# A change to a kernel

A Trainium2 kernel in raw Bass. Each change is traced through the code before it is run; then its result is given, and at the end why.

## The inputs

From the reference program:

~~~python
D_MODEL = 1024
BATCH = 1
SEQ = 256
DEPTH = 2
HEAD_DIM = 64
ATTN_Q_HEADS = 8
ATTN_KV_HEADS = 2
ATTN_GROUP = ATTN_Q_HEADS // ATTN_KV_HEADS
ATTN_WIDTH = ATTN_Q_HEADS * HEAD_DIM
ATTN_KV_WIDTH = ATTN_KV_HEADS * HEAD_DIM
WINDOW = 128
ATTN_BLOCK = 128
RWKV_HEADS = 8
RWKV_WIDTH = RWKV_HEADS * HEAD_DIM
DECAY_LORA = 64
ICLR_LORA = 64
GATE_LORA = 128
RWKV_SIZES = (RWKV_WIDTH, RWKV_WIDTH, RWKV_WIDTH, DECAY_LORA, ICLR_LORA, GATE_LORA)
RWKV_COLS = sum(RWKV_SIZES)
RWKV_LN_EPS = 64e-5
RET_HEADS = 8
RET_WIDTH = RET_HEADS * HEAD_DIM
RET_CHUNK = 128
ROPE_BASE = 10000.0
N_BRANCH = 3
IN_SIZES = (ATTN_WIDTH, ATTN_KV_WIDTH, ATTN_KV_WIDTH, RWKV_COLS,
            RET_WIDTH, RET_WIDTH, RET_WIDTH, RET_WIDTH, N_BRANCH * D_MODEL)
IN_WIDTH = sum(IN_SIZES)
D_FF = -((-8 * D_MODEL) // (3 * 256)) * 256
NORM_EPS = 1e-6
DEPTH_2 = 1
MIX_WIDTH = D_MODEL
MLSTM_WIDTH = MIX_WIDTH // 2
MLSTM_HEADS = 4
MLSTM_HEAD_DIM = MLSTM_WIDTH // MLSTM_HEADS
MLSTM_CHUNK = 128
def setup_inputs(seed=0):
    out = dict(first_inputs(seed))
    for name, value in second_inputs(seed + 1).items():
        if name != "x":
            out[name + "_2"] = value
    return out
def setup_inputs(seed=0):
    import zlib
    import numpy as np
    out = dict(_drawn_inputs(seed))
    spreads = {}
    factors = {'attn_q_norm_g': 8.0,
     'attn_k_norm_g': 8.0,
     'attn_sinks': 29.424,
     'rwkv_w2': 8.0,
     'rwkv_k_k': 7.343,
     'rwkv_k_a': 4.51,
     'rwkv_lnx_g': 4.644,
     'rwkv_lnx_b': 4.991,
     'b_ada_2': 2.696,
     'g_mix_2': 5.49,
     'conv_qk_b_2': 34.292,
     'mlstm_norm_g_2': 8.0,
     'conv_hy_b_2': 3.012,
     'hy_freq_2': 5.851,
     'hyena_norm_g_2': 8.0,
     'g_ffn_2': 5.645,
     'g_final_2': 8.007}
    for name, (base, spread) in spreads.items():
        noise = np.random.default_rng([zlib.crc32(name.encode()), seed]).standard_normal(out[name].shape)
        drawn = base * np.exp(spread * noise) if base else spread * noise
        out[name] = jnp.asarray(drawn.astype(out[name].dtype))
    for name, factor in factors.items():
        out[name] = (out[name] * factor).astype(out[name].dtype)
    return out
~~~

## The kernel

This version passes the check below. Parts that the changes do not touch are left out, as marked.

~~~python
import math
from contextlib import ExitStack
import numpy as np
import concourse.bass as bass
import concourse.mybir as mybir
from concourse.alu_op_type import AluOpType as ALU
F32 = mybir.dt.float32
U32 = mybir.dt.uint32
F32R = mybir.dt.float32r
ACT = mybir.ActivationFunctionType
AX = mybir.AxisListType.X
P = 128
T = 256
TT = T // P
D = 1024
KD = D // P
# ... lines 17 to 19 left out
HB = HEADS * HD // P
# ... lines 21 to 29 left out
B_AK, B_AV, B_R, B_K, B_V, B_LORA, B_GD, B_AQ, B_RQ, B_RK, B_RV, B_RG, B_GATE = (
    0, 1, 2, 6, 10, 14, 15, 16, 20, 24, 28, 32, 36)
RW_BLOCKS = 14
# ... lines 33 to 37 left out
LAYER_SLOTS, TWO_SLOTS, EXPERT_SLOTS = 45, 12, 12
START, TWO_BLOCKS = RING, 20
N_PROJ, N_ADA, N_MIX, N_OUT, N_FFN, N_DOWN = 30, 6, 12, 4, 22, 8
# ... lines 41 to 43 left out
Q_OUT = N_PROJ + N_ADA + 1 + N_MIX
Q_FFN = Q_OUT + N_OUT
Q_DOWN = Q_FFN + N_FFN
LAYER_BLOCKS = Q_DOWN + N_DOWN
S_ADA, S_MIX, S_OUT, S_FFN, S_DOWN = [15, 16, 17, 18, 20, 21], [19, 22, 23], 24, 26, 37
SLOT_DONE = [0] * LAYER_SLOTS
for _n in range(15):
    SLOT_DONE[_n] = 2 * _n + 2
for _s, _q in list(zip(S_ADA, Q_ADA)) + [(_s, _q[-1]) for _s, _q in zip(S_MIX, Q_MIX)]:
    SLOT_DONE[_s] = _q + 1
for _n in range(N_OUT // 2):
    SLOT_DONE[S_OUT + _n] = Q_OUT + 2 * _n + 2
for _n in range(N_FFN // 2):
# ... lines 57 to 63 stand in the diff
BASE_LEVEL, LEVELS = 5, 7
BLOCK = 1 << BASE_LEVEL
GROUPS = 2 * TT
SPLIT_A = 8
SPLIT = list(range(SPLIT_A)) + list(range(S_OUT, LAYER_SLOTS))
C_ID, C_ONES, C_BD, C_PERM, C_DUP, C_COS, C_SIN = 0, 128, 256, 384, 512, 768, 1024
C_LVL = 1280
C_GRAM = C_LVL + (LEVELS - BASE_LEVEL) * P
# ... lines 72 to 75 left out
C_N = C_HALF + 2
PL_G1, PL_G2, PL_QN, PL_KN, PL_MU, PL_W0, PL_A0, PL_KK, PL_KA, PL_RK, PL_LG, PL_LB, PL_SINK = (
    0, 8, 16, 17, 18, 32, 36, 40, 44, 48, 52, 56, 60)
PL_N = PL_SINK + 16
# ... lines 80 to 88 left out
def layer_constants():
# ... lines 90 to 103 left out
    for n in range(BASE_LEVEL, LEVELS):
        m = 1 << n
        at = C_LVL + (n - BASE_LEVEL) * P
        c[:, at:at + P] = (p // (2 * m) == f // (2 * m)) & (p // m % 2 == 0) & (f // m % 2 == 1)
# ... lines 108 to 154 left out
def pack_second(a):
    rows = lambda v: np.concatenate([v, np.zeros((P - v.shape[0],) + v.shape[1:], v.dtype)], axis=0)
    b = a["b_in_2"][0]
    bias = np.concatenate([b[:2048], b[2064:]])
    parts = [columns(a["g_mix_2"][0]), columns(a["g_ffn_2"][0]), columns(a["g_final_2"]), columns(bias),
# ... lines 160 to 164 left out
def build(nc, io):
    ctx = ExitStack()
    with ctx:
# ... lines 168 to 179 left out
        con = sb("con", [P, C_N])
        par = sb("par", [P, PL_N])
        lora = sb("lora", [P, 1024])
        proj = sb("proj", [P, 60, T])
# ... lines 184 to 189 left out
        bias = sb("bias", [P, 4])
# ... lines 191 to 226 left out
        GT, Y = w_(7168, HB, T), w_(8192, HB, T)
        GM = w_(9216, HEADS, 3 * P)
        SHIFT = w_(0, RW_BLOCKS, T)
# ... lines 230 to 242 left out
        XU_H, XU_L = rounded("xu_h", "tri", 0, [KD, T]), rounded("xu_l", "tri", KD * T, [KD, T])
        high_a, high_f = rounded("high_a", "proj", 28 * T, [2, SLOT]), rounded("high_f", "work", 8192, [2, SLOT])
        ring_low = rounded("ring_low", "ring", 0, [RING, SLOT])
        XH_A, XL_A = rounded("xh_a", "work", 9216, [KD, T]), rounded("xl_a", "work", 11264, [KD, T])
        XH_F, hT_low = rounded("xh_f", "work", 3072, [KD, T]), rounded("hT_low", "hT", 0, [KD, T])
        HID_H, HID_low = rounded("hid_h", "proj", 28 * T, [FB, T]), rounded("hid_low", "proj", 0, [FB, T])
        def width(n):
            return FB * P if n >= S_DOWN else SLOT
# ... lines 251 to 258 left out
        block_done = sem("block_done")
        const_loaded, par_loaded = sem("const_loaded"), sem("par_loaded")
        x_loaded, lora_loaded, con_loaded = sem("x_loaded"), sem("lora_loaded"), sem("con_loaded")
# ... lines 262 to 265 left out
        act_taken, dve_taken, silu_ready = sem("act_taken"), sem("dve_taken"), sem("silu_ready")
        high_ready, low_dve, low_pool, vec_order = sem("high_ready"), sem("low_dve"), sem("low_pool"), sem("vec_order")
# ... lines 268 to 278 left out
        layer_sems = range(z_ready.num, oc_ready.num + 1)
        assert sorted(s.num for s in L.values()) == list(layer_sems)
        def done(l, q):
            return START + LAYER_BLOCKS * l + q + 1
# ... lines 283 to 361 left out
        def second_sync(sp, load, by_rows):
            for n in range(TWO_SLOTS):
                if n < RING:
                    sp.wait_ge(block_done, BASE2 - (RING - 1 - n))
                else:
                    m = n - RING + 1
                    sp.wait_ge(block_done, BASE2 + (2 * m if m <= 8 else 16 + m - 8))
                s = n % RING
                if n < 8:
                    at, cols = IN2_ORDER[n]
# ... lines 372 to 374 left out
            sp.wait_ge(block_done, BASE2 + TWO_BLOCKS)
            with sp.Fori(0, EXPERTS) as e:
                for n in range(EXPERT_SLOTS):
                    sp.wait_ge(expert_slots, EXPERT_SLOTS * e + EXPERT_SLOTS + n - RING_E + 1)
                    sp.sem_inc(slot_freed, 1)
# ... lines 380 to 387 left out
            sp.wait_ge(h2_ready, 3)
            sp.dma_start(io["yT"].rearrange("(k p) t -> p k t", p=P), hT[:, :, :]).then_inc(out_done, 16)
            sp.wait_ge(out_done, 16)
        def second_pool(pool):
            pool.wait_ge(layer_go, LAYERS)
        def second_tensor(pe):
# ... lines 394 to 404 left out
            def product(q, weight, moving, kn, n_blocks=2, m=P, hyena_at=None):
# ... lines 406 to 415 left out
                mm.then_inc(block_done, 1)
# ... lines 417 to 457 left out
            def mlstm():
# ... lines 459 to 466 left out
                for d in range(2):
                    for t in range(TT):
                        at = 4 * (2 * d + t)
# ... lines 470 to 561 left out
            def experts():
# ... lines 563 to 568 left out
                pe.sem_inc(scattered, 1)
# ... lines 570 to 606 left out
            pe.sem_inc(expert_slots, EXPERT_SLOTS)
# ... lines 608 to 611 left out
        def second_scalar(act):
            na = nc.scalar
            def root(n):
                act.wait_ge(ss2, n)
                na.activation(STD2, PS[:, 2, 0:T], ACT.Sqrt, bias=epsc, scale=1.0 / D).then_inc(std2, 1)
            def four_roots(n):
                act.wait_ge(r_ss, n)
                na.activation(E2F.rearrange("p a b -> p (a b)"), banks(2, 2), ACT.Sqrt, bias=epsc, scale=1.0 / P).then_inc(r_std, 1)
            act.wait_ge(par_loaded, 16 * LAYERS)
            act.wait_ge(lora_loaded, 16 * LAYERS)
            act.dma_start(c2, io["constants_2"]).then_inc(two_loaded, 16)
            act.dma_start(wrt, io["router"]).then_inc(two_loaded, 16)
            act.dma_start(hyw1, io["hy_w1_2"][0]).then_inc(two_loaded, 16)
            act.dma_start(hyw2, io["hy_w2_2"][0]).then_inc(two_loaded, 16)
            act.dma_start(HYW3[0:64, :], io["hy_w3_2"][0]).then_inc(two_loaded, 16)
            act.dma_start(DELTA, io["hy_deltas_2"].partition_broadcast(P).rearrange("p o n -> p (o n)")).then_inc(two_loaded, 16)
            def proj_out(lo, hi):
                for q in range(lo, hi):
                    act.wait_ge(block_done, BASE2 + q + 1)
                    at = IN2_BLOCKS[q // 2]
                    for b in range(2):
                        if at is None:
                            n = 2 * (q % 2) + b
                            ins = na.activation(G4[0:H2, n, :], PS[0:H2, q % 2, T * b:T * (b + 1)], ACT.Identity,
                                                bias=p2[0:H2, P2_BG + n:P2_BG + n + 1])
                        else:
                            n = at + 2 * (q % 2) + b
                            ins = na.activation(proj[:, n, :], PS[:, q % 2, T * b:T * (b + 1)], ACT.Sigmoid if at == 12 else ACT.Identity,
                                                bias=p2[:, P2_BIN + n:P2_BIN + n + 1])
                    ins.then_inc(act2, 1)
# ... lines 642 to 647 left out
            def filter_spectra(lo, hi):
                for i in range(lo, hi):
                    o, s, kt = i // 4, i // 2 % 2, i % 2
                    act.wait_ge(kf_ready, i + 1)
                    na.activation(KF[:, kt, o, s, :], PS[:, 4 + i % 4, :], ACT.Copy).then_inc(kf_out, 1)
# ... lines 653 to 670 left out
            na.activation(LF[0:H2], LF[0:H2], ACT.Ln, bias=onec[0:H2, :]).then_inc(ln_rows, 1)
            act.wait_ge(m_tr, 1)
            for t in range(TT):
                na.activation(VT2[:, t, :], PS[:, 6 + t, :], ACT.Copy).then_inc(m_out, 1)
            proj_out(8, 9)
            act.wait_ge(m_tr, 2)
            na.activation(small[:, 0:16], PS[:, 5, 0:16], ACT.Copy).then_inc(m_out, 1)
            act.wait_ge(rows_ready, 2)
            na.activation(EMR[0:H2], EMR[0:H2], ACT.Exp, scale=-1.0).then_inc(em_rows, 1)
            for h in range(H2):
                act.wait_ge(m_em, h + 1)
                na.activation(EMS.rearrange("p a b -> p (a b)"), PS[:, 4, :], ACT.Copy).then_inc(m_emo, 1)
# ... lines 683 to 685 left out
            for o in range(2):
                act.wait_ge(z_tr, o + 1)
                for t in range(TT):
                    na.activation(ZTOK[:, t, :], PS[:, 6 + t, :], ACT.Copy).then_inc(z_out, 1)
# ... lines 690 to 693 left out
            for i in range(4):
                t, g = i // 2, i % 2
                act.wait_ge(tok2, i + 1)
                na.activation(tok_high[:, t, 512 * g:512 * (g + 1)], PS[:, 4 + i, :], ACT.Copy).then_inc(tok2_out, 1)
# ... lines 698 to 700 left out
            na.activation(IG.rearrange("p a b -> p (a b)"), PS[:, 2, 0:32], ACT.Copy).then_inc(ix_out, 1)
            for k in range(KD):
                act.wait_ge(xs_psum, k + 1)
                na.activation(XS[:, :, k, :], banks(4 + k % 4, 1, EXPERTS, CAP), ACT.Copy).then_inc(xs_out, 1)
            with act.Fori(0, EXPERTS) as e:
# ... lines 706 to 708 left out
                na.activation(HTE, PS[:, 4, :], ACT.Copy).then_inc(ht_out, 1)
            root(3)
        def second_vector(dve):
            nv = nc.vector
            count = [0]
            def link(ins):
                count[0] += 1
                ins.then_inc(vec2, 1)
                dve.wait_ge(vec2, count[0])
# ... lines 718 to 862 left out
            def low_tokens(lo, hi):
                for i in range(lo, hi):
                    t, c = i // 2, slice(512 * (i % 2), 512 * (i % 2) + 512)
                    dve.wait_ge(tok2_out, i + 1)
                    nv.tensor_tensor(tok_low[:, t, c], PS[:, 4 + i, :], tok_high[:, t, c].bitcast(F32), ALU.subtract).then_inc(tok2_low, 1)
            def route():
# ... lines 869 to 873 left out
                nv.tensor_tensor(LOG, lg, wide(m), ALU.subtract).then_inc(rt_max, 1)
# ... lines 875 to 927 left out
            for n in range(4):
                dve.wait_ge(block_done, BASE2 + 16 + n + 1)
# ... lines 930 to 946 left out
        def _(sp):
            def load(slot, pieces):
                for dst, src in pieces:
                    sp.dma_start(dst, src).then_inc(ring_full[slot], 16)
# ... lines 951 to 957 left out
            for l in range(LAYERS):
                for n in range(LAYER_SLOTS):
                    if n >= RING:
                        sp.wait_ge(block_done, START + LAYER_BLOCKS * l + SLOT_DONE[n - RING])
                    else:
                        sp.wait_ge(block_done, START + LAYER_BLOCKS * l - (RING - 1 - n))
                    sp.sem_inc(slot_freed, 1)
                    s = n % RING
                    if n in S_ADA:
# ... lines 967 to 972 stand in the diff
                        by_rows(io["w_out"][l][:, 512 * (n - S_OUT):512 * (n - S_OUT + 1)], s, 512)
                    elif n < S_DOWN:
                        c = 256 * (n - S_FFN)
                        load(s, [(ring[:, s, 2048 * g:2048 * (g + 1)].rearrange("p (k n) -> p k n", n=256),
                                  io[("w_ffn_gate", "w_ffn_up")[g]][l][:, c:c + 256].rearrange("(k p) n -> p k n", p=P))
                                 for g in range(2)])
                    else:
                        c = P * (n - S_DOWN)
                        by_rows(io["w_ffn_down"][l][:, c:c + P], s, P)
            second_sync(sp, load, by_rows)
        @block.gpsimd
        def _(pool):
            pool.memset(bias[:, 0:1], EPS).then_inc(bias_set, 1)
            pool.memset(bias[:, 1:2], LNX_EPS).then_inc(bias_set, 1)
            pool.memset(bias[:, 2:3], 1.0).then_inc(bias_set, 1)
            def low_parts(l, lo, hi):
                for j in range(lo, hi):
                    n = SPLIT[j]
                    c = slice(width(n) // 2, width(n))
                    w = ring[:, n % RING, c]
# ... lines 993 to 1004 stand in the diff
                low_parts(l, 5, SPLIT_A)
                pool.wait_ge(oa_out, 3)
                pool.memset(w_(9216, 3072), 0.0).then_inc(gm_zero, 1)
                cos = con[:, C_COS:C_COS + T].unsqueeze(1).broadcast_to([P, HB, T])
                for n, at in enumerate((B_RQ, B_RK)):
                    x = proj[:, at:at + HB, :]
                    pool.wait_ge(rot_ready, n + 1)
# ... lines 1012 to 1014 left out
                low_parts(l, SPLIT_A, SPLIT_A + 2)
                pool.wait_ge(layer_fin, 3 * (l + 1))
                pool.sem_clear(layer_sems)
                pool.sem_inc(layer_go, 1)
                low_parts(l, SPLIT_A + 2, len(SPLIT))
            second_pool(pool)
        @block.tensor
        def _(pe):
            nt = nc.tensor
            def taken(l, q):
                if q >= 2:
                    pe.wait_ge(act_taken if BY_ACT[q - 2] else dve_taken, taken_at(l, q - 2))
                elif l:
                    pe.wait_ge(dve_taken, taken_at(l - 1, LAYER_BLOCKS + q - 2))
            def ada(l, n):
# ... lines 1030 to 1036 left out
                mm.then_inc(block_done, 1)
            def ada_columns(l):
                taken(l, Q_COLS)
                pe.wait_ge(dve_taken, taken_at(l, Q_ADA[-1]))
                for b in range(4):
                    mm = nt.matmul(PS[:, bank(l, Q_COLS), N_ADA * b:N_ADA * (b + 1)], mod_rows[:, P * b:P * (b + 1)], con[:, C_SEL:C_SEL + N_ADA],
                                   start=True, stop=True)
                mm.then_inc(block_done, 1)
            def product(l, q, weight, moving, kn, n_blocks=2):
# ... lines 1046 to 1049 left out
                mm.then_inc(block_done, 1)
            def first_product(l, i, q, n, weight):
                j = SPLIT.index(n)
                m = 2 * l + i
                h, w = high(n), ring_low[:, n % RING, :]
                pe.wait_ge(high_ready, len(SPLIT) * l + j + 1)
                taken(l, q)
                for b in range(2):
                    out = PS[:, bank(l, q), T * b:T * (b + 1)]
                    for k in range(KD):
# ... lines 1060 to 1062 left out
                        nt.matmul(out, h[:, c:c + P], XU_H[:, k, :], start=(k == 0), stop=False)
                    if b == 0:
                        if m == 0:
                            pe.wait_ge(con_loaded, 16)
                        norm_sums(m, 0, KD)
                        pe.wait_ge(xu_low, KD * (m + 1))
                    for k in range(KD):
                        c = weight(b, k)
# ... lines 1071 to 1077 stand in the diff
                mm.then_inc(block_done, 1)
# ... lines 1079 to 1085 stand in the diff
                    out = PS[:, bank(l, q), T * b:T * (b + 1)]
                    for k in range(kn):
                        c = weight(b, k)
                        nt.matmul(out, h[:, c:c + P], high_x[:, k, :], start=(k == 0), stop=False)
                        nt.matmul(out, w[:, c:c + P], high_x[:, k, :], start=False, stop=False)
                    if b == 0 and low_at is not None:
                        pe.wait_ge(h_ready, low_at)
                    for k in range(kn):
                        c = weight(b, k)
                        mm = nt.matmul(out, h[:, c:c + P], low_x[:, k, :], start=False, stop=(k == kn - 1))
                mm.then_inc(block_done, 1)
# ... lines 1097 to 1105 left out
                    s, half = q // 2 % RING, q % 2
                    if half == 0:
                        pe.wait_ge(ring_full[s], full(l, q // 2))
                    product(l, q, lambda b, k: ring[:, s, 512 * k + P * (2 * half + b):512 * k + P * (2 * half + b + 1)],
                            lambda k: hT[:, k, :], KD)
            def split_project(l, lo, hi):
                for q in range(lo, hi):
# ... lines 1113 to 1124 stand in the diff
                mm.then_inc(signal, 1)
            def lora_products():
                pe.wait_ge(lora_in, 2)
                for b in range(HB):
                    mm = nt.matmul(PS[:, 2 + b // 2, T * (b % 2):T * (b % 2 + 1)], lora[0:64, P * b:P * (b + 1)],
                                   proj[0:64, B_LORA, :], start=True, stop=True)
                mm.then_inc(lora_done, 1)
                for b in range(HB):
                    mm = nt.matmul(PS[:, 4 + b // 2, T * (b % 2):T * (b % 2 + 1)], lora[64:128, P * b:P * (b + 1)],
                                   proj[64:128, B_LORA, :], start=True, stop=True)
# ... lines 1135 to 1139 left out
            def rwkv_prep():
# ... lines 1141 to 1144 left out
                for t in range(TT):
                    for b in range(HB):
                        mm = nt.transpose(PS[:, 4 + t, P * b:P * (b + 1)], proj[:, B_V + b, P * t:P * (t + 1)], ident)
# ... lines 1148 to 1176 left out
            def rwkv_grams(t):
                cols = slice(P * t, P * (t + 1))
# ... lines 1179 to 1253 left out
            def attention(l):
# ... lines 1255 to 1270 left out
                for r, (t, heads) in enumerate(ROUNDS):
# ... lines 1272 to 1274 left out
                    for n, h in enumerate(heads):
                        at = n * w
# ... lines 1277 to 1329 left out
            def mix(l, br, lo, hi):
                src, at, ready = ((proj, B_AQ, oa_out), (Y, 0, ob_ready), (proj, B_RQ, oc_ready))[br]
# ... lines 1332 to 1335 left out
                for i in range(lo, hi):
                    product(l, Q_MIX[br][i], lambda b, k: ring[:, s, D * k + P * (2 * i + b):D * k + P * (2 * i + b + 1)],
                            lambda k: src[:, at + k, :], HB)
            def out(l):
                pe.wait_ge(h_ready, 6 * l + 3)
                for n in range(2):
                    for i in range(2):
                        split_product(l, Q_OUT + 2 * n + i, S_OUT + n, lambda b, k: 512 * k + P * (2 * i + b), XH_F, hT_low, KD)
            def ffn(l):
                for n in range(N_FFN // 2):
                    for g in range(2):
                        q, w = Q_FFN + 2 * n + g, lambda b, k: 2048 * g + 256 * k + P * b
                        if n + g == 0:
                            first_product(l, 1, q, S_FFN, w)
                        elif n == 0:
                            split_product(l, q, S_FFN, w, XU_H, XU_L, KD)
                        else:
                            if n == 1 and g == 0:
                                pe.wait_ge(h_ready, 6 * l + 4)
                            split_product(l, q, S_FFN + n, w, XH_F, hT_low, KD, low_at=6 * l + 5 if n == 1 and g == 0 else None)
                pe.wait_ge(h_ready, 6 * l + 6)
                for n in range(N_DOWN):
                    split_product(l, Q_DOWN + n, S_DOWN + n, lambda b, k: P * k, HID_H, HID_low, FB, 1)
            pe.sem_inc(block_done, START)
            for l in range(LAYERS):
# ... lines 1361 to 1385 left out
                pe.sem_inc(layer_fin, 1)
                out(l)
                ffn(l)
            pe.wait_ge(dve_taken, taken_at(LAYERS - 1, LAYER_BLOCKS - 1))
# ... lines 1390 to 1392 left out
        def _(act):
            na = nc.scalar
            def proj_out(l, lo, hi):
                for q in range(lo, hi):
                    act.wait_ge(block_done, done(l, q))
                    f = ACT.Copy
                    if 2 * q >= B_GATE:
                        f = ACT.Sigmoid
                    elif 2 * q >= B_RG:
                        f = ACT.Silu
                    na.activation(proj[:, 2 * q:2 * q + 2, :].rearrange("p a b -> p (a b)"), PS[:, bank(l, q), :], f).then_inc(act_taken, 1)
            def high_weights(l, *slots):
                for n in slots:
                    act.wait_ge(ring_full[n % RING], full(l, n))
                    if n in (1, 2):
                        act.wait_ge(block_done, done(l, -1))
                    elif n - 2 in SPLIT:
                        act.wait_ge(block_done, done(l, SLOT_DONE[n - 2] - 1))
                    w = slice(0, width(n))
                    na.activation(high(n)[:, w], ring[:, n % RING, w], ACT.Copy).then_inc(high_ready, 1)
            def norm_root(m):
# ... lines 1414 to 1420 stand in the diff
                for n, (dst, col) in enumerate(((X1, PL_W0), (AT, PL_A0))):
                    act.wait_ge(lora_done, n + 1)
                    for b in range(HB):
                        na.activation(dst[:, b, :], PS[:, 2 + 2 * n + b // 2, T * (b % 2):T * (b % 2 + 1)], ACT.Sigmoid,
                                      bias=par[:, col + b:col + b + 1]).then_inc(lora_out, 1)
                act.wait_ge(lora_done, 3)
                for n in range(2):
                    na.activation(GT[:, 2 * n:2 * n + 2, :].rearrange("p a b -> p (a b)"), PS[:, 6 + n, :], ACT.Copy).then_inc(lora_out, 1)
            def rwkv_prep():
# ... lines 1430 to 1432 left out
                for t in range(TT):
                    na.activation(VTOK[:, t, :], PS[:, 4 + t, :], ACT.Copy).then_inc(tok_out, 1)
# ... lines 1435 to 1441 left out
            def rwkv_decayed():
                act.wait_ge(tok_ready, 2)
                for n in range(2):
                    na.activation(BKT[:, n, :], PS[:, 6 + n, :], ACT.Copy).then_inc(tok_out, 1)
            def rwkv_blocks_transposed(t):
                act.wait_ge(tq_ready, t + 1)
                for n in range(2):
                    g = 2 * t + n
                    na.activation(Q0[:, 4 * g:4 * g + 4, :].rearrange("p a b -> p (a b)"), PS[:, 6 + n, :], ACT.Copy).then_inc(q0_ready, 1)
            def rwkv_chunk(t):
                act.wait_ge(rhs_ready, t + 1)
                for odd in range(2):
                    na.activation(RHS[:, odd::2, :], banks(6 + odd, 1, HB, HD), ACT.Copy).then_inc(rhs_out, 1)
                act.wait_ge(u_ready, t + 1)
                na.activation(U[:, :, :].rearrange("p a b -> p (a b)"), PS[:, 2, :], ACT.Copy).then_inc(u_out, 1)
                act.wait_ge(y_ready, t + 1)
                na.activation(Y[:, :, P * t:P * (t + 1)], banks(3, 1, HB, P), ACT.Copy).then_inc(y_out, 1)
            def rwkv_norm():
                act.wait_ge(y_ready, 2)
                act.dma_start(w_(9216, HEADS * 3 * P), io["decay"]).then_inc(dec_loaded, 16)
                act.wait_ge(ln_ss, 2)
                na.activation(X2[:, :, :].rearrange("p a b -> p (a b)"), banks(6, 2), ACT.Sqrt, bias=lnxc, scale=1.0 / HD).then_inc(ln_std, 1)
            def attention(l):
                act.wait_ge(att_ss, 2)
                na.activation(ATS[:, 0:HB, :].rearrange("p a b -> p (a b)"), banks(2, 2), ACT.Sqrt, bias=epsc, scale=1.0 / HD).then_inc(att_std, 1)
                na.activation(ATS[:, HB, :], PS[:, 4, 0:T], ACT.Sqrt, bias=epsc, scale=1.0 / HD).then_inc(att_std, 1)
                act.wait_ge(att_tr, 1)
                na.activation(VATT[:, :, :].rearrange("p a b -> p (a b)"), PS[:, 6, 0:T], ACT.Copy).then_inc(att_kv, 1)
                proj_out(l, 20, 22)
                act.wait_ge(att_tr, 2)
                na.activation(KDUP[:, :, :].rearrange("p a b -> p (a b)"), PS[:, 5, :], ACT.Copy).then_inc(att_kv, 1)
                for r, (t, heads) in enumerate(ROUNDS):
# ... lines 1474 to 1476 left out
                    proj_out(l, *BESIDE_SOFTMAX[r])
                    act.wait_ge(pt_ready, r + 1)
                    na.activation(PT[:, :, :].rearrange("p a b -> p (a b)"), banks(6, 2), ACT.Copy).then_inc(pt_out, 1)
                    proj_out(l, *BESIDE_COPY[r])
                    act.wait_ge(oa_ready, r + 1)
                    b0, b1 = (0, 4) if t == 0 else (2 * (r - 1), 2 * r)
                    na.activation(proj[:, B_AQ + b0:B_AQ + b1, P * t:P * (t + 1)],
                                  PS[:, 4, P * b0:P * b1].rearrange("p (a b) -> p a b", b=P), ACT.Copy).then_inc(oa_out, 1)
            def retention():
                act.wait_ge(vr_ready, 1)
                for t in range(TT):
                    na.activation(VRET[:, t, :], PS[:, 6 + t, :], ACT.Copy).then_inc(vr_out, 1)
                act.wait_ge(oc_psum, 1)
                na.activation(proj[:, B_RQ:B_RQ + HB, :].rearrange("p a b -> p (a b)"), banks(6, 2), ACT.Copy).then_inc(oc_out, 1)
                act.wait_ge(oc_ss, 1)
                na.activation(XR[:, :, :].rearrange("p a b -> p (a b)"), banks(2, 2), ACT.Sqrt, bias=epsc, scale=1.0 / HD).then_inc(oc_std, 1)
            def ffn(l):
                for n in range(N_FFN // 2):
                    if n == 0:
                        act.wait_ge(dve_taken, taken_at(l, Q_FFN))
                        na.activation(SILU[:, 0, :], SILU[:, 0, :], ACT.Silu).then_inc(silu_ready, 1)
                    else:
                        act.wait_ge(block_done, done(l, Q_FFN + 2 * n))
                        if n >= 2:
                            act.wait_ge(dve_taken, taken_at(l, Q_FFN + 2 * n - 3))
                        na.activation(SILU[:, n % 2, :], PS[:, bank(l, Q_FFN), :], ACT.Silu).then_inc(act_taken, 1)
                    high_weights(l, S_FFN + 2 + n)
                    if n == 1 and l + 1 < LAYERS:
                        act.wait_ge(h_ready, 6 * l + 4)
                        act.dma_start(par[:, :], io["layer_params"][l + 1]).then_inc(par_loaded, 16)
                        act.dma_start(lora[:, :], io["layer_lora"][l + 1]).then_inc(lora_loaded, 16)
# ... lines 1508 to 1525 stand in the diff
                proj_out(l, 6, 7)
                high_weights(l, 5)
                proj_out(l, 7, 9)
                if l:
                    act.wait_ge(layer_go, l)
                lora_inputs()
                proj_out(l, 9, 10)
                high_weights(l, 6)
                proj_out(l, 10, 11)
                lora_outputs()
                proj_out(l, 11, 12)
                rwkv_prep()
                high_weights(l, 7)
                proj_out(l, 12, 14)
                rwkv_exponentials()
                proj_out(l, 14, 18)
                rwkv_decayed()
                proj_out(l, 18, 20)
                attention(l)
                proj_out(l, 29, 30)
# ... lines 1546 to 1551 left out
                act.wait_ge(block_done, done(l, Q_MIX[1][-1]))
                act.wait_ge(oc_ready, 1)
                act.sem_inc(layer_fin, 1)
# ... lines 1555 to 1559 left out
            act.wait_ge(dve_taken, taken_at(LAYERS - 1, LAYER_BLOCKS - 1))
            act.wait_ge(layer_go, LAYERS)
            second_scalar(act)
        @block.vector
        def _(dve):
            nv = nc.vector
            count = [0]
            def link(ins):
                count[0] += 1
# ... lines 1569 to 1575 stand in the diff
            def high_part(h, x):
                return nv.tensor_copy(h, x)
            def low_part(low, x, h):
                return nv.tensor_tensor(low, x, h.bitcast(F32), ALU.subtract)
            def square(n):
                x = slice(2 * n, 2 * n + 2)
                nv.tensor_tensor(SQ[:, x, :], xT[:, x, :], xT[:, x, :], ALU.mult).then_inc(sq_ready, 1)
            def unscaled_high(k, gain):
                nv.tensor_scalar(XU_H[:, k, :], xT[:, k, :], par[:, gain + k:gain + k + 1], None, ALU.mult).then_inc(xu_high, 1)
            def unscaled_low(m, k, gain):
                dve.wait_ge(xu_high, KD * m + k + 1)
                nv.scalar_tensor_tensor(XU_L[:, k, :], xT[:, k, :], par[:, gain + k:gain + k + 1], XU_H[:, k, :].bitcast(F32),
                                        ALU.mult, ALU.subtract).then_inc(xu_low, 1)
# ... lines 1589 to 1592 left out
            rstd_wide = RSTD.unsqueeze(1).broadcast_to([P, 2, T])
            def norm(gain, high_x, low_x, ready):
                for k in range(KD):
                    ins = nv.scalar_tensor_tensor(hT[:, k, :], xT[:, k, :], par[:, gain + k:gain + k + 1], RSTD, ALU.mult, ALU.mult)
                link(ins)
                high_part(high_x[:, :, :], hT[:, :, :]).then_inc(h_ready, 1)
                dve.wait_ge(h_ready, ready)
                low_part(low_x[:, :, :], hT[:, :, :], high_x[:, :, :]).then_inc(h_ready, 1)
# ... lines 1601 to 1619 stand in the diff
                nv.tensor_tensor(X3, KK, KK, ALU.mult).then_inc(kk_sq, 1)
                low_weights(l, 6)
                dve.wait_ge(lora_out, 8)
                for b in range(HB):
                    for t in range(TT):
                        c = slice(P * t, P * (t + 1))
                        ins = nv.tensor_tensor_scan(X2[:, b, c], ones, X1[:, b, c], 0.0, ALU.mult, ALU.add)
                link(ins)
# ... lines 1628 to 1631 left out
                nv.tensor_tensor(x2c, x2c, mid.unsqueeze(2).broadcast_to([P, 8, P]), ALU.subtract).then_inc(cum_ready, 1)
                dve.wait_ge(cum_ready, 1)
                nv.tensor_tensor(X1, X2, X1, ALU.subtract).then_inc(cum_ready, 1)
                low_weights(l, 7)
# ... lines 1636 to 1639 left out
                for b in range(HB):
                    ins = nv.tensor_scalar(Y[:, b, :], AT[:, b, :], -1.0, par[:, PL_KA + b:PL_KA + b + 1], ALU.add, ALU.mult)
# ... lines 1642 to 1651 left out
                for b in range(HB):
                    ins = nv.scalar_tensor_tensor(Y[:, b, :], r[:, b, :], par[:, PL_RK + b:PL_RK + b + 1], k[:, b, :], ALU.mult, ALU.mult)
                ins.then_inc(bonus_in, 1)
            def rwkv_triangles(t):
                mask = con[:, C_GRAM:C_GRAM + P].bitcast(U32).unsqueeze(1).broadcast_to([P, 4, P])
# ... lines 1657 to 1660 left out
            def diagonal_blocks():
                dve.wait_ge(l_taken, GROUPS)
                for n in range(P // BLOCK):
                    c = slice(BLOCK * n, BLOCK * (n + 1))
# ... lines 1665 to 1667 left out
                for n in range(2):
                    ins = nv.tensor_copy(XB.rearrange("p i c -> p (i c)")[:, BLOCK // 2 * n:BLOCK // 2 * n + (BLOCK + 1) * (BLOCK // 2 - 1) + 1:BLOCK + 1],
                                         con[:, C_HALF + n:C_HALF + n + 1].broadcast_to([P, BLOCK // 2]))
# ... lines 1671 to 1679 left out
            def solved_blocks():
                dve.wait_ge(q1_zero, 1)
                for n in range(P // BLOCK):
                    c = slice(BLOCK * n, BLOCK * (n + 1))
                    ins = nv.transpose(Q1[c, :, c].rearrange("p u (c h) -> p c h u", h=2), XB[c, :, :].rearrange("p i c -> p c i"))
                ins.then_inc(q1_ready, 1)
            def rwkv_grams(t):
# ... lines 1687 to 1690 left out
                mask = con[:, C_GRAM + P:C_GRAM + 4 * P].bitcast(U32)
# ... lines 1692 to 1694 left out
            def ada_rows(l, n):
                dve.wait_ge(block_done, done(l, Q_ADA[n]))
                rows = PS[:, bank(l, Q_ADA[n]), :]
                if n == 0:
                    nv.tensor_copy(mod_rows[:, :], rows).then_inc(dve_taken, 1)
                else:
                    dve.wait_ge(dve_taken, taken_at(l, Q_ADA[n] - 1))
                    nv.tensor_tensor(mod_rows[:, :], rows, mod_rows[:, :], ALU.add).then_inc(dve_taken, 1)
            def ada_columns(l):
                dve.wait_ge(block_done, done(l, Q_COLS))
                m = MOD2[:, l, :, :]
                nv.tensor_tensor(m, PS[:, bank(l, Q_COLS), 0:4 * N_ADA].rearrange("p (n b) -> p n b", b=N_ADA), m, ALU.add).then_inc(dve_taken, 1)
            def rwkv_levels(l):
                for lev in range(BASE_LEVEL, LEVELS):
                    at = C_LVL + P * (lev - BASE_LEVEL)
                    lm = con[:, at:at + P].unsqueeze(1).broadcast_to([P, 4, P])
# ... lines 1711 to 1734 left out
            def attention(l):
                q, kk = proj[:, B_AQ:B_AQ + HB, :], proj[:, B_AK, :]
                dve.wait_ge(act_taken, taken_at(l, 9))
                dve.wait_ge(block_done, done(l, 2 * SPLIT_A - 1))
# ... lines 1739 to 1755 left out
                nv.scalar_tensor_tensor(q, q, par[:, PL_QN:PL_QN + 1], ATS[:, 0:HB, :], ALU.mult, ALU.mult).then_inc(att_qk, 1)
                nv.scalar_tensor_tensor(kk, kk, par[:, PL_KN:PL_KN + 1], ATS[:, HB, :], ALU.mult, ALU.mult).then_inc(att_qk, 1)
                solve(0, 8)
                at = 0
                for rnd, (t, heads) in enumerate(ROUNDS):
# ... lines 1761 to 1773 left out
                    nv.tensor_tensor(SK[:, 0:n], sink, MM[:, 0:n], ALU.subtract).then_inc(sc_max, 1)
# ... lines 1775 to 1785 left out
            def rwkv_norm_and_retention(l):
# ... lines 1787 to 1790 left out
                sin = con[:, C_SIN:C_SIN + T].unsqueeze(1).broadcast_to([P, HB, T])
                dve.wait_ge(act_taken, taken_at(l, 17))
                for n, at in enumerate((B_RQ, B_RK)):
                    x = proj[:, at:at + HB, :]
# ... lines 1795 to 1818 left out
            def mix(l, br, lo, hi):
                for i in range(lo, hi):
# ... lines 1821 to 1823 left out
                    dve.wait_ge(block_done, done(l, q))
                    ps = banks(bank(l, q), 1, 2, T)
                    if br == 0:
                        nv.tensor_tensor(out, ps, gate, ALU.mult).then_inc(dve_taken, 1)
                    else:
                        link(nv.tensor_tensor(gate, ps, gate, ALU.mult))
                        if i == 0:
                            dve.wait_ge(dve_taken, taken_at(l, q - 1))
                        nv.tensor_tensor(out, out, gate, ALU.add).then_inc(dve_taken, 1)
                    if br == 2:
                        dve.wait_ge(dve_taken, taken_at(l, q))
# ... lines 1835 to 1839 left out
                        if i in (0, 3):
                            low_weights(l, S_OUT + i // 3)
            def residual(l, q0, n, blocks, next_slots, m, gain):
                for i in range(n):
                    dve.wait_ge(block_done, done(l, q0 + i))
                    x = xT[:, blocks * i:blocks * (i + 1), :]
                    nv.tensor_tensor(x, x, banks(bank(l, q0 + i), 1, blocks, T), ALU.add).then_inc(dve_taken, 1)
                    dve.wait_ge(dve_taken, taken_at(l, q0 + i))
                    if gain is not None:
                        for k in range(blocks * i, blocks * (i + 1)):
                            unscaled_high(k, gain)
                        if blocks == 2 or i % 2:
                            square(blocks * i // 2)
                        for k in range(blocks * i, blocks * (i + 1)):
                            unscaled_low(m, k, gain)
                    if i in next_slots:
                        low_weights(*next_slots[i])
            def ffn(l):
                for n in range(N_FFN // 2):
                    x, h = HID[:, 2 * n:2 * n + 2, :], HID_H[:, 2 * n:2 * n + 2, :]
                    silu = SILU[:, n % 2, :].rearrange("p (a b) -> p a b", b=T)
                    dve.wait_ge(block_done, done(l, Q_FFN + 2 * n + 1))
                    if n == 0:
                        nv.tensor_tensor(x, banks(bank(l, Q_FFN + 1), 1, 2, T), rstd_wide, ALU.mult).then_inc(dve_taken, 1)
                        dve.wait_ge(dve_taken, taken_at(l, Q_FFN + 1))
                        dve.wait_ge(silu_ready, l + 1)
                        link(nv.tensor_tensor(x, x, silu, ALU.mult))
                    else:
                        dve.wait_ge(act_taken, taken_at(l, Q_FFN + 2 * n))
                        nv.tensor_tensor(x, banks(bank(l, Q_FFN + 1), 1, 2, T), silu, ALU.mult).then_inc(dve_taken, 1)
                        dve.wait_ge(dve_taken, taken_at(l, Q_FFN + 2 * n + 1))
# ... lines 1871 to 1874 left out
                    low_weights(l, S_FFN + 2 + n)
# ... lines 1876 to 1882 left out
                unscaled_low(0, i, PL_G1)
            low_weights(0, 0)
            dve.wait_ge(con_loaded, 16)
            dve.wait_ge(const_loaded, 2 * 16)
            dve.wait_ge(bias_set, 3)
            for l in range(LAYERS):
                low_weights(l, 1)
# ... lines 1890 to 1901 stand in the diff
                rwkv_chunk(l, 1)
                rwkv_norm_and_retention(l)
                dve.sem_inc(layer_fin, 1)
                mix(l, 2, 0, 4)
                residual(l, Q_OUT, N_OUT, 2, {1: (l, S_FFN)}, 2 * l + 1, PL_G2)
                low_weights(l, S_FFN + 1)
                norm_scale(2 * l + 1)
                dve.wait_ge(block_done, done(l, Q_FFN))
                nv.tensor_tensor(SILU[:, 0, :].rearrange("p (a b) -> p a b", b=T), banks(bank(l, Q_FFN), 1, 2, T), rstd_wide, ALU.mult)\
                    .then_inc(dve_taken, 1)
# ... lines 1912 to 1918 left out
                residual(l, Q_DOWN, N_DOWN, 1, after, 2 * (l + 1), PL_G1 if l + 1 < LAYERS else None)
            dve.wait_ge(dve_taken, taken_at(LAYERS - 1, LAYER_BLOCKS - 1))
# ... lines 1921 to 1924 left out
def kernel(**inputs):
# ... lines 1926 to 1929 left out
    blocks = lambda m: np.ascontiguousarray(m.reshape(KD, P, -1).transpose(1, 0, 2))
    one_more = lambda layers: np.stack(layers + [np.zeros_like(layers[0])])
    arrays["xT"] = blocks(a["x"][0].T)
# ... lines 1933 to 1936 left out
    arrays["router"] = blocks(a["w_router_2"][0])
# ... lines 1938 to 1940 left out
    arrays["constants"], arrays["decay"] = layer_constants()
    arrays["constants_2"] = second_constants()
    nc = bacc.Bacc("TRN2", target_bir_lowering=False, num_devices=1, dynamic_dma_scratch_size=1024)
    io = {}
    for n, v in arrays.items():
        v = arrays[n] = np.ascontiguousarray(v)
        io[n] = nc.dram_tensor(f"in_{n}", v.shape, mybir.dt.from_np(v.dtype), kind="ExternalInput").ap()
    io["yT"] = nc.dram_tensor("out_yT", (D, T), F32, kind="ExternalOutput").ap()
    build(nc, io)
    r = run_bass_kernel_spmd(nc, [{f"in_{n}": v for n, v in arrays.items()}], core_ids=[0])
    return np.ascontiguousarray(r.results[0]["out_yT"].T)[None]
~~~

## The check

Each version is built for the chip and then run in the instruction-level simulator with its race detector on. The run must end, and the outputs must be finite and agree with the reference within bounds. A version can fail by a data race, a semaphore race, a deadlock, NaN or inf, wrong values, a read of memory that it has not written, or a refusal by the build. The simulator fills memory that was never written with NaN and refuses most reads of bytes that still belong to an earlier tile.

## Change 1, to the kernel above

~~~diff
--- before.py
+++ after.py
@@ -57,7 +57,8 @@
     SLOT_DONE[S_FFN + _n] = Q_FFN + 2 * _n + 2
 for _n in range(N_DOWN):
     SLOT_DONE[S_DOWN + _n] = Q_DOWN + _n + 1
-BY_ACT = [2 <= q < N_PROJ or (Q_FFN < q < Q_DOWN and (q - Q_FFN) % 2 == 0) for q in range(LAYER_BLOCKS)]
+UNSCALED = 3
+BY_ACT = [UNSCALED <= q < N_PROJ or (Q_FFN < q < Q_DOWN and (q - Q_FFN) % 2 == 0) for q in range(LAYER_BLOCKS)]
 def taken_at(l, q):
     per_layer = sum(b == BY_ACT[q] for b in BY_ACT)
     return per_layer * l + sum(b == BY_ACT[q] for b in BY_ACT[:q + 1])
@@ -967,6 +968,8 @@
                         by_rows(io["w_ada_2"][0].rearrange("d (l n) -> l d n", l=LAYERS)[l][:, 512 * S_ADA.index(n):512 * S_ADA.index(n) + 512], s, 512)
                     elif n < N_PROJ // 2:
                         by_rows(io["w_in"][l][:, IN_ORDER[n]:IN_ORDER[n] + 512], s, 512)
+                        if l + n == 0:
+                            sp.dma_start(con[:, :], io["constants"]).then_inc(con_loaded, 16)
                     elif n < S_OUT:
                         by_rows(io[("w_attn_o", "w_rwkv_o", "w_ret_o")[S_MIX.index(n)]][l], s, D)
                     elif n < S_FFN:
@@ -993,12 +996,10 @@
                     pool.wait_ge(high_ready, len(SPLIT) * l + j + 1)
                     pool.tensor_tensor(ring_low[:, n % RING, c], w, high(n)[:, c].bitcast(F32), ALU.subtract).then_inc(low_pool, 1)
             for l in range(LAYERS):
-                if l == 0:
-                    pool.sem_inc(low_pool, 1)
-                low_parts(l, 0 if l else 1, 3)
+                low_parts(l, 1, 3)
                 if l:
                     pool.wait_ge(layer_go, l)
-                pool.wait_ge(block_done, done(l, 1))
+                pool.wait_ge(block_done, done(l, UNSCALED - 1))
                 pool.memset(LM, 0.0).then_inc(lm_zero, 1)
                 low_parts(l, 3, 5)
                 pool.memset(Q1, 0.0).then_inc(q1_zero, 1)
@@ -1071,7 +1072,8 @@
                         nt.matmul(out, h[:, c:c + P], XU_L[:, k, :], start=False, stop=False)
                     if b == 0:
                         pe.wait_ge(low_dve, len(SPLIT) * l + j + 1)
-                        pe.wait_ge(low_pool, len(SPLIT) * l + j + 1)
+                        if j:
+                            pe.wait_ge(low_pool, (len(SPLIT) - 1) * l + j)
                     for k in range(KD):
                         c = weight(b, k)
                         mm = nt.matmul(out, w[:, c:c + P], XU_H[:, k, :], start=False, stop=(k == KD - 1))
@@ -1079,7 +1081,8 @@
             def split_product(l, q, n, weight, high_x, low_x, kn, n_blocks=2, low_at=None):
                 j = SPLIT.index(n)
                 pe.wait_ge(low_dve, len(SPLIT) * l + j + 1)
-                pe.wait_ge(low_pool, len(SPLIT) * l + j + 1)
+                if j:
+                    pe.wait_ge(low_pool, (len(SPLIT) - 1) * l + j)
                 taken(l, q)
                 h, w = high(n), ring_low[:, n % RING, :]
                 for b in range(n_blocks):
@@ -1113,12 +1116,12 @@
                     w = lambda b, k: 512 * k + P * (2 * (q % 2) + b)
                     if q == 0:
                         first_product(l, 0, q, 0, w)
-                    elif q == 1:
-                        split_product(l, q, 0, w, XU_H, XU_L, KD)
+                    elif q < UNSCALED:
+                        split_product(l, q, q // 2, w, XU_H, XU_L, KD)
                     else:
-                        if q == 2:
+                        if q == UNSCALED:
                             pe.wait_ge(h_ready, 6 * l + 1)
-                        split_product(l, q, q // 2, w, XH_A, XL_A, KD, low_at=6 * l + 2 if q == 2 else None)
+                        split_product(l, q, q // 2, w, XH_A, XL_A, KD, low_at=6 * l + 2 if q == UNSCALED else None)
             def head_sums(bank, src, signal):
                 for n in range(2):
                     mm = nt.matmul(PS[:, bank + n, :], bd, src[:, 2 * n:2 * n + 2, :].rearrange("p a b -> p (a b)"), start=True, stop=True)
@@ -1414,7 +1417,7 @@
                 act.wait_ge(ss_ready, m + 1)
                 na.activation(STD, PS[:, 2, 0:T], ACT.Sqrt, bias=epsc, scale=1.0 / D).then_inc(std_ready, 1)
             def lora_inputs():
-                act.wait_ge(z_ready, 1)
+                act.wait_ge(z_ready, 4)
                 na.activation(proj[0:64, B_LORA, :], proj[0:64, B_LORA, :], ACT.Tanh).then_inc(lora_in, 1)
                 na.activation(proj[:, B_GD, :], proj[:, B_GD, :], ACT.Sigmoid).then_inc(lora_in, 1)
             def lora_outputs():
@@ -1508,18 +1511,18 @@
                 high_weights(l, *range(S_DOWN + 2, LAYER_SLOTS))
             act.dma_start(xT[:, :, :], io["xT"]).then_inc(x_loaded, 16)
             act.dma_start(par[:, :], io["layer_params"][0]).then_inc(par_loaded, 16)
-            act.dma_start(con[:, :], io["constants"]).then_inc(con_loaded, 16)
             act.dma_start(lora[:, :], io["layer_lora"][0]).then_inc(lora_loaded, 16)
             act.dma_start(cond[:, :, :], io["cond"]).then_inc(const_loaded, 16)
             act.dma_start(mod[:, :], io["ada_bias"]).then_inc(const_loaded, 16)
             act.dma_start(p2, io["params_2"]).then_inc(two_loaded, 16)
             act.wait_ge(bias_set, 3)
+            na.activation(bias[:, 3:4], bias[:, 2:3], ACT.Copy)
             high_weights(0, 0)
             for l in range(LAYERS):
                 high_weights(l, 1)
                 norm_root(2 * l)
                 high_weights(l, 2)
-                proj_out(l, 2, 4)
+                proj_out(l, UNSCALED, 4)
                 high_weights(l, 3)
                 proj_out(l, 4, 6)
                 high_weights(l, 4)
@@ -1569,7 +1572,7 @@
                 ins.then_inc(vec_order, 1)
                 dve.wait_ge(vec_order, count[0])
             def low_weights(l, n):
-                c = slice(0, width(n) // 2 if l or n else width(n))
+                c = slice(0, width(n) // 2 if n else width(n))
                 w = ring[:, n % RING, c]
                 dve.wait_ge(high_ready, len(SPLIT) * l + SPLIT.index(n) + 1)
                 nv.tensor_tensor(ring_low[:, n % RING, c], w, high(n)[:, c].bitcast(F32), ALU.subtract).then_inc(low_dve, 1)
@@ -1601,19 +1604,21 @@
             def scaled_tile(l, q):
                 dve.wait_ge(block_done, done(l, q))
                 nv.tensor_tensor(proj[:, 2 * q:2 * q + 2, :], banks(bank(l, q), 1, 2, T), rstd_wide, ALU.mult).then_inc(dve_taken, 1)
-            def rwkv_mix(l):
-                dve.wait_ge(dve_taken, taken_at(l, 1))
-                dve.wait_ge(act_taken, taken_at(l, 7))
-                raw = proj[:, B_R:B_R + RW_BLOCKS, :]
-                nv.tensor_tensor(SHIFT[:, :, 1:T], raw[:, :, 0:T - 1], raw[:, :, 1:T], ALU.subtract)
-                link(nv.tensor_scalar(SHIFT[:, :, 0:1], raw[:, :, 0:1], -1.0, None, ALU.mult))
-                for b in range(RW_BLOCKS):
-                    ins = nv.scalar_tensor_tensor(raw[:, b, :], SHIFT[:, b, :], par[:, PL_MU + b:PL_MU + b + 1], raw[:, b, :],
-                                                  ALU.mult, ALU.add)
+            def token_shift(l, at, blocks):
+                q = (at + blocks - 1) // 2
+                dve.wait_ge(dve_taken, taken_at(l, UNSCALED - 1))
+                if BY_ACT[q]:
+                    dve.wait_ge(act_taken, taken_at(l, q))
+                raw, shift = proj[:, at:at + blocks, :], SHIFT[:, at - B_R:at - B_R + blocks, :]
+                nv.tensor_tensor(shift[:, :, 1:T], raw[:, :, 0:T - 1], raw[:, :, 1:T], ALU.subtract)
+                link(nv.tensor_scalar(shift[:, :, 0:1], raw[:, :, 0:1], -1.0, None, ALU.mult))
+                for b in range(blocks):
+                    ins = nv.scalar_tensor_tensor(raw[:, b, :], shift[:, b, :], par[:, PL_MU + at - B_R + b:PL_MU + at - B_R + b + 1],
+                                                  raw[:, b, :], ALU.mult, ALU.add)
                 ins.then_inc(z_ready, 1)
             r, k, v = (proj[:, b:b + HB, :] for b in (B_R, B_K, B_V))
             def rwkv_prep(l):
-                dve.wait_ge(z_ready, 1)
+                dve.wait_ge(z_ready, 4)
                 for b in range(HB):
                     ins = nv.tensor_scalar(KK[:, b, :], k[:, b, :], par[:, PL_KK + b:PL_KK + b + 1], None, ALU.mult)
                 link(ins)
@@ -1890,12 +1895,18 @@
                 norm_scale(2 * l)
                 scaled_tile(l, 0)
                 norm(PL_G1, XH_A, XL_A, 6 * l + 1)
-                scaled_tile(l, 1)
-                for n in range(2, 6):
-                    low_weights(l, n)
+                for q in range(1, UNSCALED):
+                    scaled_tile(l, q)
+                low_weights(l, 2)
+                low_weights(l, 3)
                 if l:
                     dve.wait_ge(layer_go, l)
-                rwkv_mix(l)
+                token_shift(l, B_R, HB)
+                low_weights(l, 4)
+                token_shift(l, B_K, HB)
+                low_weights(l, 5)
+                token_shift(l, B_V, HB)
+                token_shift(l, B_LORA, 2)
                 rwkv_prep(l)
                 attention(l)
                 rwkv_chunk(l, 0)
~~~

### Trace

1. The hunks, in order.
- `UNSCALED = 3` changes `BY_ACT[2]` to False, so both `taken_at` counts shift.
- The sync queue now loads `con` after slot 0 of layer 0, with `con_loaded` +16.
- Pool drops its share of weight slot 0 in every layer, drops the `sem_inc`, and waits `done(l, 2)` before `LM`.
- `first_product` and `split_product` wait `low_pool` at `(len(SPLIT)-1)*l + j`, and only when `j` is nonzero.
- `split_project` gives q=2 `XU_H`/`XU_L` with slot 1; the `h_ready` waits move to q=3.
- `lora_inputs` waits `z_ready` 4.
- ACT loses the `con` DMA, gains a Copy into `bias[:, 3:4]`, and starts `proj_out` at 3.
- `low_weights` covers slot 0 at full width in every layer.
- `rwkv_mix` becomes four `token_shift` calls; `rwkv_prep` waits `z_ready` 4.
- The main DVE loop runs `scaled_tile` for q=1 and q=2 and spreads the `low_weights` calls among the shifts.

2. Taken counts. In layer 0, DVE takes q=0, 1, 2 as `dve_taken` 1, 2, 3, and ACT's first take is q=3 as `act_taken` 1. PE at q=4 calls `taken(l, 4)`, where `BY_ACT[2]` is False, so it waits `dve_taken` 3. PE at q=5 waits `act_taken` 1, and q=3 waits `dve_taken` 2. The loops `range(1, UNSCALED)` and `proj_out(l, UNSCALED, 4)` take each of q=1, 2, 3 exactly once. In layer 1 `per_layer` is computed from the same list, so the end-of-layer waits follow it. The counts agree.

3. Moved `con` load. Sync's slot 0 wait is `block_done >= START-(RING-1)`, which is 1 because `START` is `RING`, and PE begins with `pe.sem_inc(block_done, START)`. The DMA follows slot 0's loads. PE waits `con_loaded` 16 before the first `norm_sums`; DVE waits it before the layer loop. The condition `l + n == 0` holds once, so the total stays 16. Pool's read of `con` for `cos` comes after `rot_ready` from PE. Closed.

4. Pool counts. `low_parts` covers (1,3), (3,5), (5,8), (8,10), (10,len): len-1 increments per layer. Slot index j=1 in layer 0 needs 1, the first increment. For j=8 (`S_FFN`) it needs 8, the eighth. The last needs len-1. In layer 1, j=1 needs len-1+1, the first new increment. For j=0 no pool part exists, and `low_dve` covers the whole width: `c = slice(0, width(n))` when n is 0.

5. Can DVE's wider write into `ring_low[:, 0]` in layer 1 hit a PE read of the prior contents? `low_weights` waits `high_ready`; ACT posts that after `ring_full`; sync issued that load after `block_done >= START + LAYER_BLOCKS*l - (RING-1)`, which is the last block of the slot that previously held this ring place. PE read the low part within that same block. The chain orders the right half just as it did the left half. The pool write of the previous right half precedes PE's use through `low_pool`. No race here.

6. q=2 operands. Slot 1 needs `low_dve` 2 and `low_pool` 1 in layer 0. `low_weights(l, 1)` stands before the norm, and pool's `low_parts(l, 1, 3)` starts with j=1. `XU_H` and `XU_L` must survive until q=2 ends, and they alias `tri`. The pool's `LM` memset waits `done(l, 2)`, so block 2 is complete. If that wait had stayed at `done(l, 1)` the memset could have met q=2's reads; it moved too. Other `tri` users printed here, such as `Q1` by pool, come later. The three product terms in `split_product` are high·high, low·high and high·low, and `scaled_tile` multiplies by `rstd_wide`, so q=2's value is the scaled one.

7. Deadlock test at the start of a layer. PE q=0 needs `xu_low` and slot 0; q=1 needs slot 0 only; q=2 needs `dve_taken` 1, given by `scaled_tile(l, 0)`. DVE then runs `norm`, `scaled_tile` 1 and `scaled_tile` 2, with no wait on ACT beyond the root. Then `low_weights(l, 2)` needs `high_weights(l, 2)`, which ACT reaches after `norm_root`. `low_weights(l, 3)` needs ACT's `high_weights(l, 3)`, after `proj_out` q=3. PE q=3 needs slot 1 and `h_ready` 1, then 2, both posted. Pool waits `done(l, 2)` after slots 1 and 2, and PE needs only slot 1 from it for q=2. No cycle.

8. Middle part. `token_shift(B_R, 4)`: q=(2+3)//2=2, DVE's own take, so `dve_taken` at `taken_at(l, 2)` covers q=1 and q=2. `low_weights(l, 4)` needs ACT past `proj_out(4, 6)`; PE q=4, 5 use slot 2, already split. `token_shift(B_K, 4)`: q=9//2=4. `low_weights(l, 5)` needs `proj_out(6, 7)`, with PE q=6 on slot 3, split. `token_shift(B_V, 4)`: q=13//2=6. `token_shift(B_LORA, 2)`: q=15//2=7, and ACT runs `proj_out(7, 9)` before `lora_inputs`. PE q=8 uses slot 4, posted by then. All progress.

9. Shift indices. `SHIFT` slices are 0:4, 4:8, 8:12, 12:14 of 14. The `par` columns are 18 to 31, below `PL_W0`=32. The boundary column 0 and the span 1:T are both written. The Trainium skill says a same-engine read after write needs a semaphore; `link` waits on the second writer before the multiply-adds, and the skill gives VectorE a strict FIFO queue.

10. `z_ready` lies in the cleared range. DVE waits `layer_go` before the first increment, and ACT waits it before `lora_inputs`. Four increments meet the waits for 4. PE's `lora_products` waits `lora_in` 2, posted after all four shifts. PE's own wait in `rwkv_prep` is on left-out lines. `SHIFT` starts earlier than before, at `work` 0..3583, whereas `XH_A`/`XL_A` occupy 9216..13311; the prior layer's PE reads of `XH_F` ended before `done(l, 0)`, which DVE awaited.

11. `bias[:, 3:4]` is inside `[P, 4]`. The source, column 2, is covered by `bias_set` 3. No printed line reads or writes column 3 otherwise. It is a legal SBUF copy on ScalarE.

12. Weighing. The riskiest new access is PE's q=2 read of `XU_H`/`XU_L` against the `LM` memset, closed by `pool.wait_ge(block_done, done(l, UNSCALED - 1))`. The `low_pool` renumbering is closed by its count. Left-out second-phase waits are the remaining uncertainty. The forecast is a pass.

Verdict before the run: it passes the check (chance of passing: 86 in 100).

### Result

The version passed the check.

## Why change 1 passed

A near version deadlocked:

~~~text
DeadlockException: Deadlock detected!
simulate(): machine quiescent with 21 timeline(s) still parked — deadlock:
  core 0 I-10407: parked on SemWait { wait: SyncWait { sync_type: semaphore, id: 123, ant_name: Some("act_taken"), wait_mode: sem_ge_imm, wait_value: Some(49), wait_reg: None }, receive_overhead_ns: 7 }
  core 0 I-277: parked on SemWait { wait: SyncWait { sync_type: semaphore, id: 106, ant_name: Some("block_done"), wait_mode: sem_ge_imm, wait_value: Some(96), wait_reg: None }, receive_overhead_ns: 0 }
[cut]
~~~

From that version to this one:

~~~diff
--- before.py
+++ after.py
@@ -1608,5 +1608,6 @@
                 q = (at + blocks - 1) // 2
                 dve.wait_ge(dve_taken, taken_at(l, UNSCALED - 1))
-                dve.wait_ge(act_taken, taken_at(l, q))
+                if BY_ACT[q]:
+                    dve.wait_ge(act_taken, taken_at(l, q))
                 raw, shift = proj[:, at:at + blocks, :], SHIFT[:, at - B_R:at - B_R + blocks, :]
                 nv.tensor_tensor(shift[:, :, 1:T], raw[:, :, 0:T - 1], raw[:, :, 1:T], ALU.subtract)
~~~

The easiest place to break is `token_shift(l, B_R, HB)`. Its last block is q = (2+4-1)//2 = 2, and `BY_ACT[2]` is now False, so `taken_at(l, 2)` is a DVE count. The line `if BY_ACT[q]:` keeps it off `act_taken`. The wait `taken_at(l, UNSCALED - 1)` on `dve_taken` already covers q=1 and q=2.

The near version lacked that guard. Of 83 blocks per layer, ACT takes 27 + 10 = 37 and DVE takes 46. In layer 0 the wrong wait asked for `act_taken` 3, which q=3 to 5 supply. In layer 1 it asked for 46 + 3 = 49, exactly the printed value.

ACT then stood at 37 and could add only q=3 to 7, reaching 42. PE's q=8 uses slot 4, and its `low_dve` share comes from `low_weights(l, 4)`, behind the stuck wait. So 49 could never arrive.

The other printed wait, `block_done` 96, lies behind q=8. It is likely the sync queue's wait to refill a ring place. `RING` is not printed, but 3 fits: 3 + 83 + 10 = 96.

The rule comes from the code: a number from `taken_at` is valid only on the semaphore that `BY_ACT[q]` names.

On a chip. No chip run of this version is shown, and a pass in the simulator leaves that open.

The trace in hindsight. The forecast was right. Step 8 decided it: it names q=2 as "DVE's own take" and walks all four shifts to progress. It never quotes `if BY_ACT[q]:` nor works out what an unguarded wait would ask for in layer 1, so the real risk is closed only in part.

Step 4 is false at "j=8 (`S_FFN`)": `SPLIT[8]` is `S_OUT`, 24, and `S_FFN`, 26, is j=10. The count of 8 stands.

Step 1 is loose where it says Pool drops its share of slot 0 "in every layer": `low_parts(l, 0 if l else 1, 3)` already gave it none in layer 0. Step 6 rested on a guess that `LM` overlaps `XU_H`/`XU_L`, since its placement is left out. It also counts `Q1` among the printed `tri` users, though the placement of `Q1` is left out too. The run settles the doubt in step 12 about left-out second-phase waits for the simulator only.

To carry over. When a change moves a block from one engine's count to another's, check every wait that takes its number from a shared counting helper against the semaphore it is applied to. Do the sum for the second layer too, because a wrong pairing may be satisfiable in the first.
